# A change to a kernel

A Trainium2 kernel in Tile for eight cores. Each change is traced through the code before it is run; then its result is given, and at the end why.

## The inputs

From the reference program:

~~~python
D_MODEL = 1024
BATCH = 1
SEQ = 128
DEPTH = 2
DEC_BATCH = 1
DEC_SEQ = 256
PAST_LEN = 128
GRID_W = 64
N_HEADS = 8
N_KV_HEADS = 2
HEAD_DIM = 64
ATTN_W = N_HEADS * HEAD_DIM
KV_W = N_KV_HEADS * HEAD_DIM
POOL_WINDOWS = (2, 4, 8, 16)
POOL_GROUPS = len(POOL_WINDOWS)
POOL_GROUP_W = 128
POOL_W = POOL_GROUPS * POOL_GROUP_W
A_IN_W = ATTN_W + 2 * KV_W + POOL_W
MIX_W = ATTN_W + POOL_W
CONV_W = D_MODEL
CONV_K = 3
PEER_HEADS = 8
PEER_NKEYS = 128
PEER_EXPERTS = PEER_NKEYS * PEER_NKEYS
PEER_TOPK = 16
PEER_DK = 128
PEER_BLOCK = 128
Q_BLOCK = 128
ROPE_THETA = 10000.0
N_ATTN_LAYERS = (DEPTH + 1) // 2
N_CONV_LAYERS = DEPTH // 2
EPS = 1e-6
kernel_name = "hybrid_diffusion_attn_pool_conv_peer_step"
_drawn_inputs = setup_float32
def setup_float32(seed: int = 0) -> dict:
    key = jax.random.key(0)
    ks = jax.random.split(key, 24)
    def nrm(k, shape, s):
        return jax.random.normal(k, shape, jnp.float32) * s
    D = D_MODEL
    return {
        "x_prompt": nrm(ks[0], (BATCH, SEQ, D), 1.0),
        "x_sample": nrm(ks[1], (DEC_BATCH, DEC_SEQ, D), 1.0),
        "cache_k": nrm(ks[2], (DEC_BATCH, N_ATTN_LAYERS, PAST_LEN, N_KV_HEADS, HEAD_DIM), 1.0),
        "cache_v": nrm(ks[3], (DEC_BATCH, N_ATTN_LAYERS, PAST_LEN, N_KV_HEADS, HEAD_DIM), 1.0),
        "c": nrm(ks[4], (DEC_BATCH, D), 1.0),
        "c_ctx": nrm(ks[5], (D,), 1.0),
        "mod_w": nrm(ks[6], (DEPTH, D, 6 * D), 0.5 * D ** -0.5),
        "mod_b": nrm(ks[7], (DEPTH, 6 * D), 0.02),
        "norm1_g": 1.0 + nrm(ks[8], (DEPTH, D), 0.02),
        "norm2_g": 1.0 + nrm(ks[9], (DEPTH, D), 0.02),
        "a_in_w": nrm(ks[10], (N_ATTN_LAYERS, D, A_IN_W), D ** -0.5),
        "a_out_w": nrm(ks[11], (N_ATTN_LAYERS, MIX_W, D), MIX_W ** -0.5),
        "q_norm_g": 1.0 + nrm(ks[12], (N_ATTN_LAYERS, HEAD_DIM), 0.02),
        "k_norm_g": 1.0 + nrm(ks[13], (N_ATTN_LAYERS, HEAD_DIM), 0.02),
        "pool_w": nrm(ks[14], (N_ATTN_LAYERS, POOL_GROUPS, POOL_GROUP_W, POOL_GROUP_W), POOL_GROUP_W ** -0.5),
        "pool_scale": 0.5 + nrm(ks[15], (N_ATTN_LAYERS, POOL_W), 0.1),
        "c_in_w": nrm(ks[16], (N_CONV_LAYERS, D, 3 * CONV_W), D ** -0.5),
        "c_conv_w": nrm(ks[17], (N_CONV_LAYERS, CONV_K, CONV_W), CONV_K ** -0.5),
        "c_out_w": nrm(ks[18], (N_CONV_LAYERS, CONV_W, D), CONV_W ** -0.5),
        "peer_wq": nrm(ks[19], (DEPTH, D, PEER_HEADS * 2 * PEER_DK), D ** -0.5),
        "peer_subkeys": nrm(ks[20], (DEPTH, 2, PEER_NKEYS, PEER_DK), PEER_DK ** -0.5),
        "peer_u": nrm(ks[21], (DEPTH, PEER_EXPERTS, D), D ** -0.5),
        "peer_v": nrm(ks[22], (DEPTH, PEER_EXPERTS, D), 0.5),
        "final_g": 1.0 + nrm(ks[23], (D,), 0.02),
    }
def setup_float32(seed=0):
    import zlib
    import numpy as np
    out = dict(_drawn_inputs(seed))
    spreads = {}
    factors = {'cache_k': 3.857,
     'cache_v': 3.38,
     'norm1_g': 2.959,
     'norm2_g': 3.024,
     'q_norm_g': 8.0,
     'k_norm_g': 2.819,
     'final_g': 2.918}
    for name, (base, spread) in spreads.items():
        noise = np.random.default_rng([zlib.crc32(name.encode()), seed]).standard_normal(out[name].shape)
        drawn = base * np.exp(spread * noise) if base else spread * noise
        out[name] = __import__('jax').numpy.asarray(drawn.astype(out[name].dtype))
    for name, factor in factors.items():
        out[name] = (out[name] * factor).astype(out[name].dtype)
    return out
def setup_inputs():
    return {k: jnp.asarray(v).astype(jnp.bfloat16) for k, v in setup_float32(0).items()}
~~~

## The kernel

This version passes the check below. Parts that the changes do not touch are left out, as marked.

~~~python
import numpy as np
from concourse import mybir, bass
BF = mybir.dt.bfloat16
F32 = mybir.dt.float32
F16 = mybir.dt.float16
I32 = mybir.dt.int32
OP = mybir.AluOpType
AF = mybir.ActivationFunctionType
AX = mybir.AxisListType
SH = ("core_a", "core_b", "hbm")
GROUPS = [list(range(8))]
EPS = 1e-6
# ... lines 13 to 54 left out
    for g, win in enumerate((2, 4, 8, 16)):
# ... lines 56 to 63 left out
def _body(tc, ins, outs):
    nc = tc.nc
    V, S, P, T = nc.vector, nc.scalar, nc.gpsimd, nc.tensor
    pid = nc.partition_id()
    rope_c = nc.inline_tensor(_rope_tables(), "rope_tab")
    band_c = nc.inline_tensor(_bands(), "band_tab")
    NT = (16, 32)
    NA = (128, 256)
    A, B = 0, 1
# ... lines 73 to 81 left out
    def next_phase(outs_, n):
        if phase[0] is not None:
            phase[0].close()
        phase[0] = Phase(outs_, n) if n else None
    def exch(out, in_, **kw):
        sem = phase[0].sems.pop(0)
        inc = phase[0].cc.remote_dma_broadcast_einops(out, in_, remote_sem=sem, **kw)
        phase[0].cc.wait_inc(sem, inc, acquire=[out])
    def gate(dma, on):
        tc.add_manual_dep(dma.ins, on.ins.name,
                          mybir.DependencyInfo(mybir.DependencyClass.Sync, mybir.DependencyReason.DATA))
# ... lines 93 to 97 left out
    with tc.sbuf_pool(name="sb", bufs=1) as sb, \
# ... lines 99 to 101 left out
        def pt(shape, dt, tag, name):
            return ps.tile(shape, dt, tag=tag, name=name, bufs=banks[tag])
        one_a = sb.tile([128, 1], F32, name="one_a")
        V.memset(one_a[:], 0.0)
        warm = sb.tile([128, 1], F32, name="warm")
        crow = sb.tile([16, 128], BF, name="crow")
        nc.sync.dma_start(out=crow[0:8, :], in_=ins["c_ctx"].rearrange("(k p) -> k p", p=128))
        S.dma_start(out=crow[8:16, :], in_=ins["c"][0].rearrange("(k p) -> k p", p=128))
        S.activation(warm[:], one_a[:], AF.Exp)
        vrow = sb.tile([128, 128], BF, name="vrow")
        V.memset(vrow[:], 0.0)
        r0 = 0
# ... lines 114 to 120 stand in the diff
            n = len(t.shape)
            if n == 2:
                return t[:]
            names = " ".join("abcdef"[:n - 1])
            return t[:].rearrange(f"p {names} -> p ({names})")
        ma = {l: sb.tile([128, 8, 12], F32, name=f"ma{l}") for l in range(2)}
        mixr, halls, hks = {}, {}, {}
        def rx_mix(l):
# ... lines 129 to 138 stand in the diff
        next_phase([flat(ma[0])] + rx_mix(0) + rx_hall(0, 1) + rx_hk(0, B), 6)
# ... lines 140 to 150 stand in the diff
            r = []
            for c in range(3):
                mw = uvt(f"modw{l}_{c}")[:].rearrange("p (k c) -> p k c", k=8)
                nc.sync.dma_start(out=mw, in_=ins["mod_w"][l].rearrange("(k p) c -> p k c", p=128)[
                    :, :, c * 256:c * 256 + 256])
                r.append(mw)
            return r
        for t in (1, 2):
# ... lines 159 to 177 stand in the diff
        T.transpose(cp_[:], crow[:], ident[0:16, 0:16])
        cvec = sb.tile([128, 16], F32, name="cvec")
        V.tensor_copy(cvec[:], cp_[:])
        sg = sb.tile([128, 16], F32, name="sg")
        S.activation(sg[:], cvec[:], AF.Exp, scale=-1.0)
        V.tensor_scalar(sg[:], sg[:], 1.0, None, OP.add)
        V.reciprocal(sg[:], sg[:])
# ... lines 185 to 197 stand in the diff
            V.tensor_scalar(v[:], in_, n * EPS, None, OP.add)
            S.activation(v[:], v[:], AF.Sqrt)
            V.reciprocal(out, v[:])
        mods, late = {}, {}
        def modulation_mm(l, modw, mp, ms):
            for m in ms:
                for k in range(8):
                    T.matmul(mp[:, m, :], lhsT=modw[m // 2][:, k, (m % 2) * 128:(m % 2) * 128 + 128], rhs=sc[:, k, :],
                             start=(k == 0), stop=(k == 7))
        def modulation_x(l, mp):
            mine = sb.tile([128, 6, 2], F32, name=f"mine{l}")
            late["mine"] = V.tensor_tensor(mine[:], mp[:],
                            vcol("mod_b", 6 * l, 6 * l + 6).unsqueeze(2).to_broadcast([128, 6, 2]), OP.add)
            exch(ma[l][:], mine[:].rearrange("p m s -> p (m s)"), repeat="R p f -> S p R f")
        def modulation(l, modw):
            mp = pt([128, 6, 2], F32, "sc", f"mp{l}")
            modulation_mm(l, modw, mp, range(6))
            modulation_x(l, mp)
        def modulation_b(l):
            mv = ma[l][:].rearrange("p r (m s) -> p (r m) s", s=2).rearrange("p (t k) s -> p t k s", k=8)
            sca = sb.tile([128, 2, 8, 2], F32, name=f"sca{l}")
            for n, key in ((0, "n1"), (1, "n2")):
                i = V.scalar_tensor_tensor(sca[:, n], mv[:, 3 * n + 1], 1.0,
                                       vcol(key, 8 * l, 8 * l + 8).unsqueeze(2).to_broadcast([128, 8, 2]),
                                       OP.add, OP.mult)
            mods[l] = (mv, sca)
            return i
        def mvec(l, t, s):
            mv, sca = mods[l]
            src = sca[:, t // 3] if t % 3 == 1 else mv[:, t]
            return src[:, :, s:s + 1].to_broadcast([128, 8, NT[s]])
        preload(AF.Sqrt)
        ss = m0.tile([128, 3], F32, name="ss")
        rst = m0.tile([128, 3], F32, name="rst")
        xs = xt[:].bitcast(F16)
        win = m0.tile([128, 8, 320], BF, name="win")
# ... lines 234 to 244 stand in the diff
                hp = pt([128, 2, 384], F16, ("tr", "tr", "sc", "g")[k // 2], f"hp{k}")
            hps.append(hp[:, k % 2, :])
        mp0 = pt([128, 6, 2], F32, "sc", "mp0")
        for i, t in enumerate((1, 2, 0)):
            junk = m0.tile([128, 1024], BF, name="junk", tag="junk", bufs=2)
            S.activation(junk[:], xt[:, t, :], AF.Square, accum_out=ss[:, t:t + 1])
            rsq(rst[:, t:t + 1], ss[:, t:t + 1], 1024)
            V.tensor_scalar(xs[:, t, :], xt[:, t, :], rst[:, t:t + 1], None, OP.mult)
# ... lines 253 to 263 stand in the diff
        band = m0.tile([128, 640], F16, name="band")
        nc.sync.dma_start(out=band[:], in_=band_c[bass.ds(pid // 2, 1)].rearrange("a p f -> (a p) f"))
        poolw = m0.tile([128, 64], BF, name="poolw")
        nc.sync.dma_start(out=poolw[:], in_=ins["pool_w"][0, 0])
        pscb = m0.tile([128, 1], BF, name="pscb")
        nc.sync.dma_start(out=pscb[64:128, :], in_=ins["pool_scale"].rearrange("a p -> p a"))
        xo = m0.tile([48, 1024], BF, name="xo")
# ... lines 271 to 277 stand in the diff
        gs = m0.tile([128, 2, 2, 64], F32, name="gs")
        def gains():
            V.tensor_copy(gain[:, 0, :], gp[:, 0:64])
            V.tensor_scalar(gain[:, 1, :], gp[:, 64:128], 8.0, None, OP.mult)
            for t in range(2):
                P.tensor_tensor(gc[:, t], gain[:], rope[:, t, 0:1, :].to_broadcast([128, 2, 64]), OP.mult)
                for a in range(2):
                    g4 = gain[:, a].rearrange("p (s h f) -> p s h f", s=2, h=2)
                    o4 = gs[:, t, a].rearrange("p (s h f) -> p s h f", s=2, h=2)
                    r4 = rope[:, t, 1].rearrange("p (s h f) -> p s h f", s=2, h=2)
# ... lines 288 to 297 left out
        zps = {t: pt([128, 320], F32, "mm", f"zp{t}") for t in (1, 2, 0)}
# ... lines 299 to 305 left out
        for ts in ((1, 2), (0,)):
# ... lines 307 to 312 left out
        for o, cols in ((0, bass.ds(576 - kv * 64, 64)), (64, bass.ds(704 - kv * 64, 64))):
# ... lines 314 to 316 left out
        vh = m0.tile([128, 4, 64], F16, name="vh")
# ... lines 318 to 324 left out
        def u_units(l, engs):
            uts, uns = [], {}
            def load(c, on=None):
                un = sb.tile([128, 2, 1024], BF, name=f"un{l}_{c}", tag="un", bufs=3)
# ... lines 329 to 332 left out
            def unit(c, j, eng):
                if j == 0:
                    uts.append(uvt(f"ut{l}_{c}")[:].rearrange("p (j k e) -> p j k e", j=2, k=8))
                un, ut = uns[c], uts[c]
# ... lines 337 to 354 left out
        def scorew_units(l, wq, sk, eng):
            skT = sb.tile([128, 2, 128], BF, name=f"skT{l}", tag="skT")
            wqT = uvt(f"wqT{l}")[:].rearrange("p (a k e) -> p a k e", a=2, k=8)
            ws = sb.tile([128, 8, 256], F16, name=f"ws{l}", tag="ws")
            def copy(o, i):
                if eng == "V":
                    V.tensor_copy(o, i)
                else:
                    S.copy(o, i)
# ... lines 364 to 373 left out
            def wsu(k):
                wsp = pt([128, 2, 2, 128], F32, "tr", "wsp")
# ... lines 376 to 378 left out
                copy(ws[:, k:k + 2, :], wsp[:].rearrange("p j a e -> p j (a e)"))
            return [skt, lambda: wqt(0), lambda: wqt(1)] + [(lambda k=k: wsu(k)) for k in range(0, 8, 2)], ws
        def load_v(l, c, vts, on):
            vt = uvt(f"vt{l}_{c}")[:].rearrange("p (j d) -> p j d", j=2)
            gate(nc.sync.dma_start(out=vt, in_=ins["peer_v"][l, c * 256:c * 256 + 256].rearrange(
                "(j p) d -> p j d", p=128)), on)
# ... lines 385 to 391 stand in the diff
        uload(2)
        wo0 = sb.tile([128, 8, 1024], BF, name="wo0", tag="wo")
        for h in range(2):
            gate(nc.sync.dma_start(out=wo0[64 * h:64 * h + 64],
                                   in_=ins["a_out_w"][0, 512 * h:512 * h + 512].rearrange("(r p) d -> p r d", p=64)),
                 mod0_done)
        modw1 = []
        def load_modw1(c):
            mw = uvt(f"modw1_{c}")[:].rearrange("p (k c) -> p k c", k=8)
            gate(nc.sync.dma_start(out=mw, in_=ins["mod_w"][1].rearrange("(k p) c -> p k c", p=128)[
# ... lines 402 to 408 left out
        vts0, vts1 = [], []
        for_u0 = iter(uu0)
        def fill(it, n=1):
            for _ in range(n):
                f = next(it, None)
                if f:
                    f()
        sqs = m0.tile([128, 6, 64], F32, name="sqs")
        s7 = m0.tile([128, 6], F32, name="s7")
        r7 = m0.tile([128, 6], F32, name="r7")
        qk = m0.tile([128, 3, 2, 64], F32, name="qk")
        qh = m0.tile([128, 3, 2, 64], F16, name="qh")
# ... lines 421 to 442 stand in the diff
        for h in range(2):
            V.tensor_tensor(o6[:, :, h], q6[:, :, 1 - h], g6[:, :, h], OP.mult)
        V.tensor_tensor(qh[:, 1:3], t1[:], t2[:], OP.add)
        qT = m0.tile([64, 384], F16, name="qT")
        kT = m0.tile([64, 512], F16, name="kT")
        qkb = pt([64, 640], F16, "sc", "qkb")
        T.transpose(qkb[:, 512:640], ckh[:], identh[:])
        for t in (1, 2):
            T.transpose(qkb[:, t * 128 - 128:t * 128], qh[:, t, 0, :], identh[:])
# ... lines 452 to 457 stand in the diff
        qka = pt([64, 256], F16, "sc", "qka")
        mx = m0.tile([128, 3], F32, name="mx")
        zs = m0.tile([128, 3], F32, name="zs")
        pr = m0.tile([128, 3, 384], F16, name="pr")
        pT = m0.tile([128, 896], F16, name="pT")
        sps = {}
        def scores(t):
            ks, n = (0, 128) if t == 0 else (128, 384)
            sps[t] = sp = pt([128, 512], F32, "mm", "sp")
# ... lines 467 to 487 left out
        dp = pt([128, 384], F32, "g", "dp")
        T.matmul(dp[:, 0:128], lhsT=ph[:, 0, :], rhs=band[:, 0:128], start=True, stop=True)
        for kt in range(2):
            T.matmul(dp[:, 128:384], lhsT=ph[:, 1 + kt, :], rhs=band[:, 128 + kt * 256:384 + kt * 256],
# ... lines 492 to 504 stand in the diff
        S.activation(mixs[B][64:128], yp[64:128, 128:384].rearrange("p (s t) -> p s t", s=8), AF.Copy,
                     scale=psc[64:128, :])
        soft2(0)
        opb = pt([128, 256], F32, "mm", "opb")
        for kt in range(3):
            T.matmul(opb[0:64, :], lhsT=vh[:, 1 + kt, :], rhs=pT[:, 128 + kt * 256:384 + kt * 256],
                     start=(kt == 0), stop=(kt == 2))
        V.tensor_copy(mixs[B][0:64], opb[0:64, :].rearrange("p (s t) -> p s t", s=8))
        def mix_exch(s, m):
            exch(mixr[s][:], m[:], rearrange="R p S f -> S p R f")
# ... lines 515 to 525 left out
        xp_ = pt([128, 8, 48], BF, "sc", "xp_")
        for k in range(8):
            T.transpose(xp_[:, k, :], xo[:, k * 128:k * 128 + 128], ident[0:48, 0:48])
        x = {}
        off = (0, 16)
        def xtile(s, name):
            return sb.tile([128, 8, NT[s]], F32, name=f"x{name}{s}", tag=f"x{s}", bufs=2)
# ... lines 533 to 545 stand in the diff
            oys[s] = yp = pt([128, 8, NT[s]], F32, "g" if s == A else "sc", f"oy{s}")
            for d in range(8):
# ... lines 548 to 560 stand in the diff
            v = wk.tile([128, w], F32, name="rnv", tag=f"rnv{w}", bufs=1)
            y = wk.tile([128, w], F32, name="rny", tag=f"rny{w}", bufs=1)
            a = wk.tile([128, w], F32, name="rna", tag=f"rna{w}", bufs=1)
            V.tensor_scalar(v[:], in_, n * EPS, None, OP.add)
# ... lines 565 to 573 stand in the diff
            for k in range(8):
                T.matmul(np_[:], lhsT=ones[:], rhs=q[:, k, :], start=(k == 0), stop=(k == 7))
            r = wk.tile([128, n], F32, name="nr", tag=f"nr{s}")
            if newton:
                rsq_newton(r[:], np_[:], 1024, n)
# ... lines 579 to 592 stand in the diff
            hall[s] = halls[l, n, s]
            exch(hall[s][:], hs[:], repeat="R p k t -> S p k R t")
        rt = {}
        def score_mm(s, ws):
            rt[s] = []
            for t in range(NA[s] // 128):
                sp = pt([128, 256], F32, "sc", "rsp")
                for k in range(8):
# ... lines 601 to 610 stand in the diff
                                       iota[:], OP.bitwise_and, OP.bitwise_or)
                sv = wk.tile([128, 2, 16], F32, name="sv", tag="sv")
                se2 = wk.tile([128, 2, 128], F32, name="se2", tag="se2")
                for a in range(2):
                    V.max(sv[:, a, 0:8], se[:, a, :])
                for a in range(2):
# ... lines 617 to 622 stand in the diff
                V.tensor_scalar(ix[:, 1, :], sv[:, 1, :].bitcast(I32), 127, None, OP.bitwise_and)
                cd = wk.tile([128, 70], F32, name="cd", tag="cd")
                pay = wk.tile([128, 70], I32, name="pay", tag="pay")
                for src, dst, op in ((sv, cd, OP.add), (ix, pay, OP.bitwise_or)):
                    for a0, na, nb, o in ((0, 2, 16, 0), (2, 6, 5, 32), (8, 8, 1, 62)):
                        V.tensor_tensor(dst[:, o:o + na * nb].rearrange("p (a b) -> p a b", a=na),
                                        src[:, 0, a0:a0 + na].unsqueeze(2).to_broadcast([128, na, nb]),
                                        src[:, 1, 0:nb].unsqueeze(1).to_broadcast([128, na, nb]), op)
                ct = wk.tile([128, 70], F32, name="ct", tag="ct")
                V.tensor_scalar(ct[:], cd[:], cd[:, 0:1], -VAL_RANGE, OP.subtract, OP.max)
                ki = wk.tile([128, 70], I32, name="ki", tag="ki")
                V.tensor_scalar(ki[:], ct[:], VAL_RANGE, VAL_ONE * 2 ** VAL_BITS, OP.add, OP.mult)
                kf = wk.tile([128, 70], F32, name="kf", tag="kf")
                V.scalar_tensor_tensor(kf[:].bitcast(I32), ki[:], -(2 ** VAL_BITS), pay[:], OP.bitwise_and,
                                       OP.bitwise_or)
                kf2 = wk.tile([128, 70], F32, name="kf2", tag="kf2")
# ... lines 639 to 648 stand in the diff
            V.tensor_scalar(qv[:], ki16, VAL_BITS, None, OP.logical_shift_right)
            e = wk.tile([128, nt, 16], F32, name="e", tag=f"e{s}", bufs=1)
            th = wk.tile([128, nt, 16], F32, name="th", tag=f"th{s}", bufs=1)
            S.activation(th[:], qv[:], AF.Tanh, scale=0.5 / VAL_ONE, bias=nrange[:])
            V.tensor_scalar(dec[:, 0], ki16, 7, 127, OP.logical_shift_right, OP.bitwise_and)
            V.tensor_scalar(dec[:, 1], ki16, 127, None, OP.bitwise_and)
            tt = wk.tile([128, nt, 3, 16], F16, name="tt", tag=f"tt{s}", bufs=1)
            V.tensor_copy(tt[:, :, 0:2, :].rearrange("p t j k -> p j t k"), dec[:])
            V.tensor_scalar(e[:], th[:], -1.0, 1.0, OP.mult, OP.add)
            V.reciprocal(e[:], e[:])
            V.scalar_tensor_tensor(e[:], th[:], 1.0, e[:], OP.add, OP.mult)
            z = wk.tile([128, nt], F32, name="z", tag=f"z{s}", bufs=1)
            V.tensor_reduce(z[:], e[:], AX.X, OP.add)
            V.reciprocal(z[:], z[:])
            V.tensor_tensor(tt[:, :, 2, :], e[:], z[:].unsqueeze(2).to_broadcast([128, nt, 16]), OP.mult)
            rt[s] = tt
        def hk_exch(s, l):
            nt = NA[s] // 128
            tp = pt([48, NA[s]], F16, "tr", "tp")
            for t in range(nt):
                T.transpose(tp[:, t * 128:t * 128 + 128], rt[s][:, t].rearrange("p j k -> p (j k)"), identh[:])
            ts = wk.tile([48, NA[s]], F16, name="ts", tag=f"ts{s}", bufs=1)
            V.tensor_copy(ts[:], tp[:])
            exch(hks[s][:], ts[:], rearrange="R (j k) (S t) -> S (R k) j t", sizes=dict(k=16))
        oab = {}
        def onehot(s, c):
            oa = pp.tile([128, 128, 16], F16, name="oa", tag="oa", bufs=2)
            ob = pp.tile([128, 128, 16], F16, name="ob", tag="ob", bufs=2)
            def bc(j):
                return hks[s][:, j, c * 16:c * 16 + 16].unsqueeze(1).to_broadcast([128, 128, 16])
            V.tensor_tensor(ob[:], ramp[:], bc(1), OP.is_equal)
            V.tensor_tensor(oa[:], ramp[:], bc(0), OP.is_equal)
            V.tensor_tensor(oa[:], oa[:], bc(2), OP.mult)
            oab[s, c] = (oa, ob)
        gsds = {}
        def gate_mm(s, c, n4):
# ... lines 685 to 688 left out
            gp = pt([128, 4, 128], F32, "g", "gp")
# ... lines 690 to 693 left out
        def rx_gr(l):
            for s, c in ((B, 0), (B, 1), (A, 0)):
                grs[s, c] = pp.tile([128, 8, 16, 16], F16, name=f"gr{l}{s}{c}", tag="gr", bufs=3)
            return [flat(grs[k]) for k in ((B, 0), (B, 1), (A, 0))]
        def rx_y(l, s):
            yrs[s] = [sb.tile([128, 8, CD[s], NT[s]], F16, name=f"yr{l}{s}", tag=f"yr{s}", bufs=8 // CD[s])
                      for _ in range(8 // CD[s])]
            return [flat(t) for t in yrs[s]]
# ... lines 702 to 715 left out
        def wmul(s, c):
            sl = slice(c * 16, c * 16 + 16)
            for j in range(0, 16, 8):
                a = acts[s][:, j:j + 8, :, sl].rearrange("p j r n -> p r j n")
                V.tensor_tensor(a, a, grs[s, c][:, :, j:j + 8, :], OP.mult)
        yrs = {}
        CD = (4, 2)
        def v_step(s, vts, l):
            cur = {}
            cd = CD[s]
            def step(d):
# ... lines 727 to 730 left out
                vp = pt([128, NA[s]], F32, "mm", "vpp")
# ... lines 732 to 740 left out
        def ysum_mm(s, cs):
            if cs[0] == 0:
                yrs[s, "p"] = pt([128, 8, NT[s]], F32, "sc", f"ysum{s}")
            ysum = yrs[s, "p"]
            cd = CD[s]
            for c in cs:
                for r in range(8):
                    T.matmul(ysum[:, cd * c:cd * c + cd, :], lhsT=identh[:], rhs=yrs[s][c][:, r], start=(r == 0),
                             stop=(r == 7))
        def ysum_x(s, l):
            gated_add(s, l, 5, yrs[s, "p"][:], f"v{l}")
        nq = {}
# ... lines 753 to 764 left out
        S.copy(vo[:, 0, :], vh[:, 0, :])
        S.copy(ok[:], zpo[:, 0:64])
        S.activation(oks[:], zpo[:, 0:64], AF.Square, accum_out=so[:])
        outproj_x(B, 0)
        P.tensor_tensor(ko[:, 0, :], qk[:, 0, 1, :], gain[:, 1, :], OP.mult)
        rsq(so[:], so[:], 64)
        V.scalar_tensor_tensor(ko[:, 1, :], ok[:], so[:], gain[:, 1, :], OP.mult, OP.mult)
        outproj_mm(A, wo0, 0)
        norm_gather(B, 0, 1, *nq[B])
        outproj_x(A, 0)
        sw0[3]()
# ... lines 776 to 786 stand in the diff
        flush()
        load_cin(1)
        nc.sync.dma_start(out=outs[2][0, 0], in_=ko[:])
        nc.sync.dma_start(out=outs[3][0, 0], in_=vo[:])
        m0p.__exit__(None, None, None)
        ppp = tc.sbuf_pool(name="pp", bufs=1, reuse_waits="tile")
        pp = ppp.__enter__()
        wo1 = sb.tile([128, 8, 1024], BF, name="wo1", tag="wo")
        def load_wo1(q):
            gate(nc.sync.dma_start(out=wo1[:, 2 * q:2 * q + 2, :], in_=ins["c_out_w"][0].rearrange(
                "(r p) d -> p r d", p=128)[:, 2 * q:2 * q + 2, :]), last["i"])
        def gq(s, c, a, b):
            def f():
                for n4 in range(a, b):
                    gate_mm(s, c, n4)
                if b == 4:
                    gate_ex(s, c)
            return f
        def join(*ds):
            r = {}
            for d in ds:
                for i, f in d.items():
                    r.setdefault(i, []).extend(f)
            return r
# ... lines 811 to 832 stand in the diff
                    4: [gq(A, 0, 3, 4)], 6: [lambda: wmul(A, 0)]}
        def load_wq1():
            late["wq"] = scorew_load(1, last["i"])
        uu1, uts1, uload = u_units(1, "VSSVSVSVSSSSSSSS")
        uload1 = uload
        peer_u(0, uts0, ws0, vts0, for_u0, ({}, {
            2: [lambda: load_cin(2)], 8: [lambda: load_modw1(0)], 13: [lambda: load_modw1(1)],
        }))
        for_u1 = iter(uu1)
        late["sw"] = []
        def load_wq1b():
            load_wq1()
            sw, late["ws1"] = scorew_units(1, *late["wq"], "V")
            late["sw"] += sw
        def sw1():
            late["sw"].pop(0)()
        run(8, v_step(B, vts0, 0), join(a_gates(), {
            0: [lambda: load_modw1(2), load_wq1b],
# ... lines 851 to 862 stand in the diff
            3: [lambda: norm_gather(B, 1, 0, *nq[B])],
        })
        cps = {}
        def conv_mm(s):
            cps[s] = []
            for j in (1, 2, 0):
                cp = pt([128, NA[s]], F32, "mm", f"cp{j}")
# ... lines 870 to 873 left out
        def conv_rest(s):
# ... lines 875 to 881 left out
            V.tensor_scalar(cy[:], ups[:, 0:n], vcol("cw", 0, 1), None, OP.mult)
            V.scalar_tensor_tensor(cy[:], ups[:, 1:n + 1], vcol("cw", 1, 2), cy[:], OP.mult, OP.add)
            V.scalar_tensor_tensor(cy[:], ups[:, 2:n + 2], vcol("cw", 2, 3), cy[:], OP.mult, OP.add)
            mixc = sb.tile([128, 8, NT[s]], F16, name=f"mixc{s}", tag=f"mixs{s}")
            V.tensor_tensor(mixc[:], cps[s][2][:].rearrange("p (r t) -> p r t", r=8),
                            cy[:].rearrange("p (r t) -> p r t", r=8), OP.mult)
            mix_exch(s, mixc)
        conv_mm(B)
        conv_rest(B)
        ysum_mm(A, (0, 1))
        ysum_x(A, 0)
# ... lines 893 to 943 stand in the diff
~~~

## The check

Each version is built for the chip and then run in the instruction-level simulator with its race detector on. The run must end, and the outputs must be finite and agree with the reference within bounds. A version can fail by a data race, a semaphore race, a deadlock, NaN or inf, wrong values, a read of memory that it has not written, or a refusal by the build. The simulator fills memory that was never written with NaN and refuses most reads of bytes that still belong to an earlier tile. Tile gives a tile its slot at its first write; tiles of one tag take their slots in the order in which the code first writes them, while other ready work may be reordered; a deadlock over slots is found when the kernel is built. The race detector takes semaphore waits and drains, with what follows from them, as order. Queue order serves between TensorE's matmuls and transposes, except in the row-tile case below; on another engine it does not order a compute instruction's write after an earlier compute instruction's read, whatever the distance. It also counts as data races, when nothing orders them, two engines on one PSUM bank and 32-partition quadrant, reads included; two matmuls from different row tiles of one tiling mode into one bank and quadrant; and two Pool instructions in which different Q7 cores both read or both write the same 16 partitions, the cores being counted from each operand's start partition. A wait on an engine's compute instruction covers its earlier compute instructions. Most reads of SBUF or PSUM bytes last written under another tensor's name are refused, padding included.

## Change 1, to the kernel above

~~~diff
--- before.py
+++ after.py
@@ -114,7 +114,7 @@
         rows = {}
         def addrows(key, ap, n):
             nonlocal r0
-            S.dma_start(out=vrow[r0:r0 + n, :], in_=ap)
+            P.dma_start(out=vrow[r0:r0 + n, :], in_=ap)
             rows[key] = r0
             r0 += n
         def flat(t):
@@ -129,10 +129,10 @@
             for s in (B, A):
                 mixr[s] = sb.tile([128, 8, NT[s]], F16, name=f"mixr{l}{s}", tag=f"mixr{s}")
             return [flat(mixr[s]) for s in (B, A)]
-        def rx_hall(l, n):
-            for s in (B, A):
+        def rx_hall(l, n, ss=(B, A)):
+            for s in ss:
                 halls[l, n, s] = sb.tile([128, 8, 8, NT[s]], F16, name=f"hall{l}{n}{s}", tag=f"hall{n}{s}")
-            return [flat(halls[l, n, s]) for s in (B, A)]
+            return [flat(halls[l, n, s]) for s in ss]
         def rx_hk(l, s):
             hks[s] = sb.tile([128, 3, NT[s]], F16, name=f"hk{l}{s}", tag=f"hk{s}")
             return [flat(hks[s])]
@@ -140,11 +140,6 @@
         m0p = tc.sbuf_pool(name="m0", bufs=1)
         m0 = m0p.__enter__()
         xt = m0.tile([128, 3, 1024], BF, name="xt")
-        addrows("mod_b", ins["mod_b"].rearrange("l (m p) -> (l m) p", p=128), 12)
-        addrows("n1", ins["norm1_g"].rearrange("l (k p) -> (l k) p", p=128), 16)
-        addrows("n2", ins["norm2_g"].rearrange("l (k p) -> (l k) p", p=128), 16)
-        addrows("fg", ins["final_g"].rearrange("(k p) -> k p", p=128), 8)
-        addrows("cw", ins["c_conv_w"][0], 3)
         def uvt(name):
             return sb.tile([128, 2048], BF, name=name, tag="uv", bufs=16)
         def load_modw(l):
@@ -159,19 +154,28 @@
             nc.sync.dma_start(out=xt[:, t, :], in_=ins["x_sample"][0, t * 128 - 128:t * 128, :])
         nc.sync.dma_start(out=xt[:, 0, :], in_=ins["x_prompt"][0])
         modw0 = load_modw(0)
-        grow = m0.tile([1, 128], BF, name="grow")
-        S.dma_start(out=grow[:, 0:64], in_=ins["q_norm_g"][:, :])
-        S.dma_start(out=grow[:, 64:128], in_=ins["k_norm_g"][:, :])
         ident = sb.tile([128, 128], BF, name="ident")
         V.memset(ident[:], 0.0)
         P.affine_select(ident[:], ident[:], pattern=[[-1, 128]], compare_op=OP.not_equal, fill=1.0, base=0,
                         channel_multiplier=1)
+        addrows("mod_b", ins["mod_b"].rearrange("l (m p) -> (l m) p", p=128), 12)
+        addrows("n1", ins["norm1_g"].rearrange("l (k p) -> (l k) p", p=128), 16)
+        addrows("n2", ins["norm2_g"].rearrange("l (k p) -> (l k) p", p=128), 16)
+        addrows("fg", ins["final_g"].rearrange("(k p) -> k p", p=128), 8)
+        addrows("cw", ins["c_conv_w"][0], 3)
+        grow = m0.tile([1, 128], BF, name="grow")
+        P.dma_start(out=grow[:, 0:64], in_=ins["q_norm_g"][:, :])
+        P.dma_start(out=grow[:, 64:128], in_=ins["k_norm_g"][:, :])
         identh = sb.tile([128, 128], F16, name="identh")
         V.tensor_copy(identh[:], ident[:])
         ones = sb.tile([128, 128], BF, name="ones")
         V.memset(ones[:], 1.0)
         nrange = sb.tile([128, 1], F32, name="nrange")
         V.memset(nrange[:], -VAL_RANGE / 2)
+        def keep_warm(n):
+            wz = pt([128, 128], F32, "mm", "wz")
+            for _ in range(n):
+                T.matmul(wz[:], lhsT=ones[:], rhs=ones[:], start=True, stop=True)
         def preload(func):
             S.activation(warm[:], one_a[:], func)
         cp_ = pt([128, 16], BF, "tr", "cp_")
@@ -185,13 +189,9 @@
         sc = sb.tile([128, 8, 2], F16, name="sc")
         V.tensor_tensor(sc[:].rearrange("p k s -> p s k"), cvec[:].rearrange("p (s k) -> p s k", s=2),
                         sg[:].rearrange("p (s k) -> p s k", s=2), OP.mult)
-        vp = pt([128, 128], BF, "tr", "vp")
-        T.transpose(vp[:], vrow[:], ident[:])
         vec = sb.tile([128, 128], F32, name="vec")
-        V.tensor_copy(vec[:], vp[:])
         def vcol(key, a, b):
             return vec[:, rows[key] + a:rows[key] + b]
-        V.tensor_scalar(vec[:, rows["n1"]:rows["fg"] + 8], vec[:, rows["n1"]:rows["fg"] + 8], 32.0, None, OP.mult)
         def rsq(out, in_, n):
             w = in_.shape[-1]
             v = wk.tile([128, w], F32, name="rsv", tag=f"rsv{w}")
@@ -234,11 +234,11 @@
         wino = m0.tile([128, 8, 128], BF, name="wino")
         aw = ins["a_in_w"][0].rearrange("(k p) c -> p k c", p=128)
         kv = pid // 4
-        for o, cols in ((0, bass.ds(pid * 64, 64)), (64, bass.ds(kv * 64 + 512, 64))):
+        for o, cols in ((0, bass.ds(pid * 64, 64)), (64, bass.ds(kv * 64 + 512, 64)),
+                        (128, bass.ds(kv * 64 + 640, 64))):
             nc.sync.dma_start(out=win[:, :, o:o + 64], in_=aw[:, :, cols])
-        wz = pt([128, 128], F32, "mm", "wz")
-        for _ in range(16):
-            T.matmul(wz[:], lhsT=ones[:], rhs=ones[:], start=True, stop=True)
+        nc.sync.dma_start(out=win[:, :, 192:320], in_=aw[:, :, bass.ds(pid // 2 * 128 + 768, 128)])
+        keep_warm(16)
         hps = []
         for k in range(8):
             if k % 2 == 0:
@@ -253,11 +253,14 @@
             for k in range(8):
                 T.transpose(hps[k][:, t * 128:t * 128 + 128], xs[:, t, k * 128:k * 128 + 128], identh[:])
             modulation_mm(0, modw0, mp0, (2 * i, 2 * i + 1))
+        vp = pt([128, 128], BF, "mm", "vp")
+        T.transpose(vp[:], vrow[:], ident[:])
+        V.tensor_copy(vec[:], vp[:])
+        V.tensor_scalar(vec[:, rows["n1"]:rows["fg"] + 8], vec[:, rows["n1"]:rows["fg"] + 8], 32.0, None, OP.mult)
         modulation_x(0, mp0)
-        gate(nc.sync.dma_start(out=win[:, :, 128:192], in_=aw[:, :, bass.ds(kv * 64 + 640, 64)]), late["mine"])
-        nc.sync.dma_start(out=win[:, :, 192:320], in_=aw[:, :, bass.ds(pid // 2 * 128 + 768, 128)])
+        keep_warm(16)
         rope = m0.tile([128, 2, 2, 64], F32, name="rope")
-        nc.sync.dma_start(out=rope[:], in_=rope_c[:])
+        gate(nc.sync.dma_start(out=rope[:], in_=rope_c[:]), late["mine"])
         ckv = m0.tile([128, 2, 64], BF, name="ckv")
         nc.sync.dma_start(out=ckv[:, 0, :], in_=ins["cache_k"][0, 0, :, 0, :])
         nc.sync.dma_start(out=ckv[:, 1, :], in_=ins["cache_v"][0, 0, :, 0, :])
@@ -271,7 +274,7 @@
         nc.sync.dma_start(out=xo[0:16, :], in_=ins["x_prompt"][0, bass.ds(pid * 16, 16), :])
         nc.sync.dma_start(out=xo[16:48, :], in_=ins["x_sample"][0, bass.ds(pid * 32, 32), :])
         late["m0"] = modulation_b(0)
-        gp = pt([128, 128], F32, "sc", "gp")
+        gp = pt([128, 128], F32, "mm", "gp")
         T.matmul(gp[:], lhsT=ones[0:1, :], rhs=grow[:], start=True, stop=True)
         gain = m0.tile([128, 2, 64], F32, name="gain")
         gc = m0.tile([128, 2, 2, 64], F32, name="gc")
@@ -385,7 +388,7 @@
             vts += [vt[:, 0], vt[:, 1]]
         wq0, sk0 = scorew_load(0, mod0_done)
         sw0, ws0 = scorew_units(0, wq0, sk0, "S")
-        uu0, uts0, uload = u_units(0, "S")
+        uu0, uts0, uload = u_units(0, "SV" + "S" * 14)
         last = {"i": mod0_done}
         uload(0)
         uload(1)
@@ -421,22 +424,22 @@
         ph = m0.tile([128, 3, 128], F16, name="ph")
         t1 = m0.tile([128, 2, 2, 64], F32, name="t1")
         t2 = m0.tile([128, 2, 2, 64], F32, name="t2")
-        for t in (1, 2, 0):
-            S.activation(sqs[:, 2 * t:2 * t + 2].rearrange("p a d -> p (a d)"), zps[t][:, 0:128], AF.Square)
-        V.tensor_reduce(s7[:], sqs[:], AX.X, OP.add)
+        def sq(ts, a, b):
+            for t in ts:
+                S.activation(sqs[:, 2 * t:2 * t + 2].rearrange("p a d -> p (a d)"), zps[t][:, 0:128], AF.Square)
+            V.tensor_reduce(s7[:, a:b], sqs[:, a:b], AX.X, OP.add)
+            rsq(r7[:, a:b], s7[:, a:b], 64)
+        sq((1, 2), 2, 6)
         sw0[0]()
-        rsq(r7[:], s7[:], 64)
-        sw0[1]()
         def qn(t):
             V.tensor_tensor(qk[:, t], zps[t][:, 0:128].rearrange("p (a d) -> p a d", a=2),
                             r7[:, 2 * t:2 * t + 2].unsqueeze(2).to_broadcast([128, 2, 64]), OP.mult)
         qn(1)
         qn(2)
+        sq((0,), 0, 2)
         preload(AF.Exp)
-        for t in (1, 2, 0):
-            S.copy(ph[:, t, :], zps[t][:, 192:320])
-            S.copy(vh[:, t, :], zps[t][:, 128:192])
-        V.tensor_tensor(t1[:], qk[:, 1:3], gc[:], OP.mult)
+        sw0[1]()
+        P.tensor_tensor(t1[:], qk[:, 1:3], gc[:], OP.mult)
         q6 = qk[:, 1:3].rearrange("p t a (s h f) -> p (t a s) h f", s=2, h=2)
         g6 = gs[:].rearrange("p t a (s h f) -> p (t a s) h f", s=2, h=2)
         o6 = t2[:].rearrange("p t a (s h f) -> p (t a s) h f", s=2, h=2)
@@ -452,6 +455,9 @@
             T.transpose(qkb[:, t * 128 + 128:t * 128 + 256], qh[:, t, 1, :], identh[:])
         V.tensor_copy(qT[:, 128:384], qkb[:, 0:256])
         S.copy(kT[:, 128:512], qkb[:, 256:640])
+        for t in (1, 2, 0):
+            S.copy(ph[:, t, :], zps[t][:, 192:320])
+            S.copy(vh[:, t, :], zps[t][:, 128:192])
         sw0[2]()
         qn(0)
         V.tensor_tensor(qh[:, 0], qk[:, 0], gain[:], OP.mult)
@@ -492,13 +498,14 @@
                      start=(kt == 0), stop=(kt == 1))
         dT = m0.tile([128, 384], F16, name="dT")
         S.copy(dT[:], dp[:])
-        fill(for_u0, 1)
+        keep_warm(8)
         ptb = pt([128, 3, 256], F16, "sc", "ptb")
         for t in (1, 2):
             for kt in range(3):
                 T.transpose(ptb[:, kt, (t - 1) * 128:t * 128], pr[:, t, kt * 128:kt * 128 + 128], identh[:])
         V.tensor_copy(pT[:, 128:512], ptb[:].rearrange("p a b -> p (a b)")[:, 0:384])
         S.copy(pT[:, 512:896], ptb[:].rearrange("p a b -> p (a b)")[:, 384:768])
+        keep_warm(5)
         yp = pt([128, 384], F32, "g", "yp")
         T.matmul(yp[64:128, :], lhsT=poolw[:], rhs=dT[:], start=True, stop=True)
         mixs = {s: sb.tile([128, 8, NT[s]], F16, name=f"mixs{s}", tag=f"mixs{s}") for s in (B, A)}
@@ -533,13 +540,14 @@
         for s in (B, A):
             x[s] = xtile(s, "0")
             x0_done = V.tensor_copy(x[s][:], xp_[:, :, off[s]:off[s] + NT[s]])
+        fill(for_u0, 2)
         def ftile(s, name, dt=F32):
             return wk.tile([128, 8, NT[s]], dt, name=name, tag=f"{name}{s}", bufs=1)
-        def gated_add(s, l, t, src, name):
+        def gated_add(s, l, t, src, name, e=None):
             o = ftile(s, "go")
             V.tensor_tensor(o[:], src, mvec(l, t, s), OP.mult)
             xn = xtile(s, name)
-            V.tensor_tensor(xn[:], x[s][:], o[:], OP.add)
+            (e or V).tensor_tensor(xn[:], x[s][:], o[:], OP.add)
             x[s] = xn
         oys = {}
         def outproj_mm(s, wo, l):
@@ -548,13 +556,13 @@
                 for r in range(8):
                     T.matmul(yp[:, d, :], lhsT=wo[:, r, d * 128:d * 128 + 128], rhs=mixr[s][:, r, :], start=(r == 0),
                              stop=(r == 7))
-        def outproj_x(s, l):
-            gated_add(s, l, 2, oys[s][:], f"m{l}")
-            nq[s] = norm_a_l(s, l, 1)
-        def norm_a(s, gain_):
+        def outproj_x(s, l, e=None):
+            gated_add(s, l, 2, oys[s][:], f"m{l}", e)
+            nq[s] = norm_a_l(s, l, 1, e)
+        def norm_a(s, gain_, e=None):
             xa = ftile(s, "xa")
             q = ftile(s, "nq", BF)
-            V.tensor_tensor(q[:], x[s][:], x[s][:], OP.mult)
+            (e or V).tensor_tensor(q[:], x[s][:], x[s][:], OP.mult)
             P.tensor_tensor(xa[:], x[s][:], gain_, OP.mult)
             return xa, q
         def rsq_newton(out, in_, n, w):
@@ -565,9 +573,10 @@
             V.tensor_scalar(y[:].bitcast(I32), v[:].bitcast(I32), 1, None, OP.logical_shift_right)
             V.tensor_scalar(y[:].bitcast(I32), y[:].bitcast(I32), -1.0, float(0x5f3759df), OP.mult, OP.add)
             for i in range(3):
-                V.scalar_tensor_tensor(a[:], y[:], -0.5, y[:], OP.mult, OP.mult)
-                V.tensor_tensor(a[:], a[:], v[:], OP.mult)
-                V.scalar_tensor_tensor(out if i == 2 else y[:], a[:], 1.5, y[:], OP.add, OP.mult)
+                P.tensor_tensor(a[:], y[:], y[:], OP.mult)
+                P.tensor_tensor(a[:], a[:], v[:], OP.mult)
+                P.tensor_scalar(a[:], a[:], -0.5, 1.5, OP.mult, OP.add)
+                P.tensor_tensor(out if i == 2 else y[:], a[:], y[:], OP.mult)
         def norm_b(s, xa, q, out, shift, newton=False):
             n = NT[s]
             np_ = pt([128, n], F32, "g" if s == A else "sc", "np_")
@@ -579,14 +588,15 @@
             else:
                 rsq(r[:], np_[:], 1024)
             rb = r[:].unsqueeze(1).to_broadcast([128, 8, n])
+            e = P if newton else V
             if shift is None:
-                V.tensor_tensor(out, xa[:], rb, OP.mult)
+                e.tensor_tensor(out, xa[:], rb, OP.mult)
             else:
-                V.tensor_tensor(xa[:], xa[:], rb, OP.mult)
-                return V.tensor_tensor(out, xa[:], shift, OP.add)
+                e.tensor_tensor(xa[:], xa[:], rb, OP.mult)
+                return e.tensor_tensor(out, xa[:], shift, OP.add)
         hall = {}
-        def norm_a_l(s, l, n):
-            return norm_a(s, mvec(l, 3 * n + 1, s))
+        def norm_a_l(s, l, n, e=None):
+            return norm_a(s, mvec(l, 3 * n + 1, s), e)
         def norm_gather(s, l, n, xa, q, newton=False):
             hs = ftile(s, "hs", F16)
             last["i"] = norm_b(s, xa, q, hs[:], mvec(l, 3 * n, s), newton)
@@ -601,10 +611,12 @@
                     T.matmul(sp[:], lhsT=hall[s][:, k].rearrange("p r t -> p (r t)")[:, t * 128:t * 128 + 128],
                              rhs=ws[:, k, :], start=(k == 0), stop=(k == 7))
                 rt[s].append(sp)
+        tks = {}
         def topk(s):
-            nt = NA[s] // 128
-            K16 = wk.tile([128, nt, 16], F32, name="K16", tag=f"K16{s}", bufs=1)
-            for t in range(nt):
+            for t in range(NA[s] // 128):
+                topk_a(s, t)
+                topk_b(s, t)
+        def topk_a(s, t):
                 sp = rt[s][t]
                 se = wk.tile([128, 2, 128], F32, name="se", tag="se")
                 V.scalar_tensor_tensor(se[:].rearrange("p a e -> p (a e)").bitcast(I32), sp[:].bitcast(I32), -128,
@@ -617,6 +629,12 @@
                     V.match_replace(se2[:, a, :], sv[:, a, 0:8], se[:, a, :], -3.0e38)
                 for a in range(2):
                     V.max(sv[:, a, 8:16], se2[:, a, :])
+                tks[s, t] = sv
+        def topk_b(s, t):
+                sv = tks[s, t]
+                if t == 0:
+                    tks[s] = wk.tile([128, NA[s] // 128, 16], F32, name="K16", tag=f"K16{s}", bufs=1)
+                K16 = tks[s]
                 ix = wk.tile([128, 2, 16], I32, name="ix", tag="ix")
                 V.tensor_scalar(ix[:, 0, :], sv[:, 0, :].bitcast(I32), 127, 7, OP.bitwise_and,
                                 OP.logical_shift_left)
@@ -639,10 +657,9 @@
                 V.max(K16[:, t, 0:8], kf[:])
                 V.match_replace(kf2[:], K16[:, t, 0:8], kf[:], -1.0)
                 V.max(K16[:, t, 8:16], kf2[:])
-            rt[s] = K16
         def decode(s):
             nt = NA[s] // 128
-            K16 = rt[s]
+            K16 = tks[s]
             ki16 = K16[:].bitcast(I32)
             dec = wk.tile([128, 2, nt, 16], I32, name="dec", tag=f"dec{s}", bufs=1)
             qv = wk.tile([128, nt, 16], I32, name="qv", tag=f"qv{s}", bufs=1)
@@ -776,11 +793,12 @@
         sw0[4]()
         sw0[5]()
         sw0[6]()
+        keep_warm(20)
         norm_gather(A, 0, 1, *nq[A])
         preload(AF.Gelu)
         fill(for_u0, 1)
         flush()
-        fill(for_u0, 1)
+        keep_warm(8)
         score_mm(B, ws0)
         topk(B)
         fill(for_u0, 2)
@@ -811,22 +829,23 @@
         def gphase(l):
             if l == 0:
                 return rx_gr(0) + rx_hk(0, A) + rx_y(0, B) + [flat(ma[1])], 9
-            fas.update({s: sb.tile([NT[s], 8, 1024], BF, name=f"fa{s}", tag="wo") for s in (B,)})
-            return rx_gr(1) + rx_hk(1, A) + rx_y(1, B) + rx_y(1, A) + [flat(fas[B])], 11
-        fas = {}
+            fins.update({s: sb.tile([128, 8, 8, NT[s]], F16, name=f"fin{s}", tag=f"hall0{s}") for s in (B, A)})
+            return rx_hall(1, 1, (A,)) + rx_gr(1) + rx_hk(1, A) + rx_y(1, B) + rx_y(1, A) + [flat(fins[B]), flat(fins[A])], 13
+        fins = {}
         def peer_u(l, uts, ws, vts, units, extra):
             run(16, u_step(B, uts), join(extra[0], {
-                4: [lambda: score_mm(A, ws)],
-                5: [lambda: decode(B), lambda: topk(A)],
-                8: [lambda: hk_exch(B, l), lambda: next_phase(*gphase(l)), lambda: onehot(B, 0), lambda: onehot(B, 1)],
+                5: [lambda: decode(B)],
+                7: [lambda: hk_exch(B, l), lambda: next_phase(*gphase(l))],
+                9: [lambda: onehot(B, 0)],
+                11: [lambda: score_mm(A, ws), lambda: onehot(B, 1), lambda: topk(A)],
                 12: [gq(B, 0, 0, 1)], 13: [gq(B, 0, 1, 2)], 14: [gq(B, 0, 2, 3)], 15: [gq(B, 0, 3, 4)],
             }, {j: [lambda: fill(units)] for j in range(16)},
                 {2 * i: [lambda c=c: load_v(l, c, vts, last["i"])]
                  for i, c in enumerate(range(len(vts) // 2, 8))}))
             run(16, u_step(A, uts), join({
-                0: [gq(B, 1, 0, 1)], 2: [gq(B, 1, 1, 2)], 4: [gq(B, 1, 2, 3)], 6: [gq(B, 1, 3, 4)],
-                7: [lambda: decode(A)], 10: [lambda: hk_exch(A, l)],
-                12: [lambda: wmul(B, 0), lambda: wmul(B, 1), lambda: onehot(A, 0)],
+                1: [gq(B, 1, 0, 1)], 3: [gq(B, 1, 1, 2)], 5: [gq(B, 1, 2, 3)], 7: [gq(B, 1, 3, 4)],
+                10: [lambda: decode(A)], 13: [lambda: hk_exch(A, l), lambda: wmul(B, 0), lambda: wmul(B, 1),
+                                              lambda: onehot(A, 0)],
             }, extra[1]))
         def a_gates():
             return {0: [lambda: preload(AF.Sqrt)], 1: [gq(A, 0, 0, 1)], 2: [gq(A, 0, 1, 2)], 3: [gq(A, 0, 2, 3)],
@@ -851,12 +870,12 @@
             1: [lambda: uload1(0)],
             2: [lambda: uload1(1)],
             3: [lambda: load_wo1(0), sw1],
-            4: [lambda: load_wo1(1), lambda: modulation(1, modw1), sw1],
-            5: [lambda: load_wo1(2), sw1, lambda: fill(for_u1)],
-            6: [lambda: load_wo1(3), sw1, lambda: fill(for_u1), lambda: modulation_b(1)],
-            7: [sw1, lambda: fill(for_u1, 2), lambda: uload1(2)],
+            4: [lambda: load_wo1(1), sw1, lambda: fill(for_u1)],
+            5: [lambda: load_wo1(2), lambda: modulation(1, modw1), sw1, lambda: fill(for_u1)],
+            6: [lambda: load_wo1(3), sw1, lambda: fill(for_u1)],
+            7: [sw1, lambda: fill(for_u1), lambda: uload1(2), lambda: modulation_b(1)],
         }))
-        next_phase(rx_y(0, A) + rx_hall(1, 0) + rx_mix(1) + rx_hall(1, 1) + rx_hk(1, B), 9)
+        next_phase(rx_y(0, A) + rx_hall(1, 0) + rx_mix(1) + rx_hall(1, 1, (B,)) + rx_hk(1, B), 8)
         run(8, v_step(A, vts0, 0), {
             0: [lambda: ysum_mm(B, (0, 1, 2)), sw1, sw1],
             1: [lambda: ysum_mm(B, (3,)), lambda: ysum_x(B, 0), lambda: nq.update({B: norm_a_l(B, 1, 0)})],
@@ -893,51 +912,58 @@
         nq[A] = norm_a_l(A, 1, 0)
         fill(for_u1, 1)
         norm_gather(A, 1, 0, *nq[A])
+        keep_warm(10)
         outproj_mm(B, wo1, 1)
         outproj_x(B, 1)
         fill(for_u1, 1)
         flush()
+        keep_warm(8)
         norm_gather(B, 1, 1, *nq[B])
+        preload(AF.Gelu)
         conv_mm(A)
         conv_rest(A)
         flush()
         fill(for_u1, 3)
+        keep_warm(8)
         score_mm(B, late["ws1"])
-        outproj_mm(A, wo1, 1)
-        outproj_x(A, 1)
-        fill(for_u1, 2)
-        norm_gather(A, 1, 1, *nq[A])
-        preload(AF.Gelu)
         topk(B)
         flush()
-        peer_u(1, uts1, late["ws1"], vts1, for_u1, ({}, {}))
+        peer_u(1, uts1, late["ws1"], vts1, for_u1, ({
+            2: [lambda: outproj_mm(A, wo1, 1)], 6: [lambda: outproj_x(A, 1, P)],
+            8: [lambda: norm_gather(A, 1, 1, *nq[A], newton=True)]
+        }, {}))
         run(8, v_step(B, vts1, 1), a_gates())
         fss = {}
         def final_a(s):
             nq[s] = norm_a(s, vcol("fg", 0, 8).unsqueeze(2).to_broadcast([128, 8, NT[s]]))
         def final_b(s):
-            fn = ftile(s, "fn", BF)
-            norm_b(s, *nq[s], fn[:], None)
-            n = NT[s]
-            fp = pt([n, 1024], BF, "tr", "fp")
+            hs = ftile(s, "hs", F16)
+            norm_b(s, *nq[s], hs[:], None)
+            exch(fins[s][:], hs[:], repeat="R p k t -> S p k R t")
+        def final_t(s, t):
+            fp = pt([128, 1024], F16, "tr", "fp")
             for k in range(8):
-                T.transpose(fp[:, k * 128:k * 128 + 128], fn[:, k, :], ident[:])
-            fs = sb.tile([n, 1024], BF, name=f"fs{s}", tag="un", bufs=3)
-            V.tensor_copy(fs[:], fp[:])
-            if s == A:
-                fas[A] = sb.tile([n, 8, 1024], BF, name="faA", tag="wo")
-                next_phase([flat(fas[A])], 1)
-            fa = fas[s]
-            exch(fa[:], fs[:], repeat="R p f -> S p R f")
-            nc.sync.dma_start(out=outs[s][0].rearrange("(r t) d -> t r d", r=8), in_=fa[:])
+                T.transpose(fp[:, k * 128:k * 128 + 128],
+                            fins[s][:, k].rearrange("p r t -> p (r t)")[:, t * 128:t * 128 + 128], identh[:])
+            fs = sb.tile([128, 1024], BF, name=f"fs{s}", tag="un", bufs=3)
+            if t == 0:
+                S.copy(fs[:, 0:512], fp[:, 0:512])
+                V.tensor_copy(fs[:, 512:1024], fp[:, 512:1024])
+            else:
+                V.tensor_copy(fs[:], fp[:])
+            nc.sync.dma_start(out=outs[s][0, t * 128:t * 128 + 128, :], in_=fs[:])
         run(8, v_step(A, vts1, 1), {
             0: [lambda: ysum_mm(B, (0, 1, 2))],
             1: [lambda: ysum_mm(B, (3,)), lambda: ysum_x(B, 1), lambda: final_a(B)],
             3: [lambda: final_b(B)],
         })
-        ysum_mm(A, (0, 1))
+        ysum_mm(A, (0,))
+        final_t(B, 0)
+        final_t(B, 1)
+        ysum_mm(A, (1,))
         ysum_x(A, 1)
         final_a(A)
         final_b(A)
+        final_t(A, 0)
         next_phase([], 0)
         ppp.__exit__(None, None, None)
~~~

### Trace

1. Hunks in order.
   - `addrows` moves from the S queue to the P queue and, with `grow`, sits after `ident`.
   - `rx_hall` gains `ss`.
   - `keep_warm` is added (tag "mm", unread `wz`).
   - `vp` moves from "tr" to "mm", after the `hps` transposes; `vec` is filled there.
   - The `win` loads lose their gate and `rope` gains it. `gp` moves from "sc" to "mm".
   - `u_units(0)` gets a 16-letter engine string.
   - The `s7`/`r7` work is split, `t1` goes to P, and the `ph`/`vh` copies move later.
   - `fill` calls move; `gated_add`, `norm_a` and `norm_b` can use P; `rsq_newton` loops on P.
   - `topk` splits around `tks`.
   - The phases become 8 and 13 semaphores. `fins` replaces `fas`, and the `peer_u` slots are reshuffled.
   - A's second layer-1 norm moves into `peer_u`, and the final transposes change.

2. Constants. `vcol` reads `vec`, now written late. Is there an earlier reader? The first printed use is `modulation_x(0, mp0)`, which follows `V.tensor_copy(vec[:], vp[:])` and the scaling by 32. The rows are 12, 16, 16, 8, 3, so n1 to fg is the contiguous range 12 to 52, as before. `vrow` is zeroed by V first and filled by BF-to-BF DMAs, with no cast, legal from the Pool queue. The `grow` order is unchanged relative to its matmul. Closed.

3. Loads. `win` columns 0–64, 64–128, 128–192 and 192–320 are all written. With `kv` at most 1, the third source ends at 768, and the last at 3 * 128 + 896 = 1280. Can the `rope` gate lock the sync queue? `late["mine"]` needs `mp0`, `vec` and modw0, whose loads are issued before it or on P. No cycle.

4. PSUM "mm" early. First writes run `wz`, `vp`, `wz`, `gp`, `zp1`, `zp2`, `zp0`. The bank counts are left out, but three live `zps` show at least three unless a bank is reused between them. `wz` has no reader and frees after its matmuls; `vp` frees after one copy. `gp` frees when `gains()` has read it; that call is in left-out lines. Its V copies need only `gp`, so `zp0` waiting for that slot closes a cycle only if V work ahead of the copies needs `zp0`; no printed line shows such work.

5. Could `gp`, with one contraction row, race a `wz` in a reused bank? `wz` uses the full 128 rows, which is one row tile; `gp` sits in rows 0–31 of another mode. The row-tile rule is about different tiles of one mode, and the Trainium skill says MATMULs start and complete in program order. The residual risk is small.

6. Attention front. `sq((1, 2), 2, 6)` writes `sqs` slots 2–5, reduces 2:6 and fills `r7[:, 2:6]`; `qn(1)` reads 2:4 and `qn(2)` reads 4:6. `sq((0,), 0, 2)` fills 0:2 before `qn(0)`. `rsq` makes new tags rsv4 and rsv2 of a few bytes. `t1` on P reads `qk` and `gc`, both SBUF. `zps` are now held until the later S copies, but these precede `scores`, which takes the next "mm" tiles, apart from left-out lines. `ph` and `vh` have no printed reader in the gap.

7. `keep_warm(8)` after `dT`: could `sp` tiles block it? The exponentials for tiles 1 and 2 must produce `pr` before the `ptb` transposes that follow, and probably stand in left-out lines above. `opb` wanted the same tag slightly later. No printed cycle.

8. Unit counts. Before `peer_u(0)` the changed fills were 1 + 1 + 1 + 2 = 5; now 2 + 1 + 2 = 5. For layer 1, 1 + 1 + 2 in `v_step` becomes 1 + 1 + 1 + 1, then 1 + 1 + 3, so nine units stand ready and sixteen fills follow, one per step; step j stays behind unit 9 + j. `uload1(2)` comes after the fourth unit and before the fifth, which is the first needing chunk 2. `sw1` still pops seven times.

9. Semaphores. The middle phase uses y of A 2, hall(1,0) 2, mix 2, hall(1,1,B) 1, hk B 1: 8. The pops are two `v_step` groups, two gathers, two `mix_exch`, B's gather, and `hk_exch(B)` at step 7 before `next_phase`: 8. The last phase: hall A 1, gr 3, hk A 1, y B 8/2 = 4, y A 8/4 = 2, fins 2: 13. A's gather is at step 8, after the phase opens at step 7. All cores pop in one order.

10. Receive slots. `finB` and `finA` take tags hall0B and hall0A with the same shape and dtype as `halls[1,0,s]`; those are read by `conv_mm(B)` and `conv_mm(A)`, both emitted before `peer_u(1)`. hall1A was last read by layer 0's `score_mm(A)`. Phase internals are left out, but these buffers are passed to the phase as the others are.

11. `peer_u` order. `decode(B)` 5, `hk_exch(B)` 7, `onehot(B,0)` 9, `score_mm(A)` then `onehot(B,1)` then `topk(A)` 11, gates of B,0 at 12–15. In the A run gates of B,1 are at 1, 3, 5, 7; `decode(A)` 10; at 13 `hk_exch(A)`, both `wmul`, `onehot(A,0)`. The "oa"/"ob" tags have two slots: the third tile follows every reader of the first. For l = 1, `hall[A]` is set at step 8 and read at 11. "g" is `oyA` from 2 to 6, `np_` at 8, `gp` from 12: each reader precedes the next write.

12. `topk`. `tks[s]` is created at t = 0, filled per t, read by `decode`; `rt[s]` keeps the score list until `decode` replaces it with `tt`. Keys `s` and `(s, t)` do not clash. Nothing stale.

13. P operands. `gated_add` on P adds `x` and `o`, both SBUF; V does the PSUM multiply. `norm_a` squares SBUF. In `rsq_newton`, V reads `np_` and P sees only `a`, `y`, `v`, `out`, so the rule that GpSimd cannot touch PSUM is kept. The algebra y·(1.5 − 0.5·v·y²) is the old one. Does the fp32 rounding of the magic constant matter? It shifts the seed by some tens of units in the last place, which three steps remove. All operands start at partition 0, so each Q7 core stays on its own 16 partitions; Tile supplies the waits.

14. Final. Each core sends `hs` [128, 8, NT] to `fins` with r outside t, so column r·NT + t is the global token. `final_t` transposes 128 columns per k into `fp`, 1024 F16 = 2048 bytes, one bank, dtype matching. B has t = 0, 1; A has t = 0. Output rows t·128 onward are right. `un` holds three `fs` tiles. S and V both read `fp` at t = 0: a bank collision? Tile serializes two engines on one bank within a tensor, which closes it.

15. Split `ysum_mm(A, (0,))` then `(1,)` keeps one PSUM tile; the first half is complete before the second's start flag clears bits, and data stays. The V read comes after both.

16. `modulation(1)` at step 5 follows the modw1 loads; `modulation_b(1)` at step 7 precedes `norm_a_l(B, 1, 0)` in the next run, and the ma[1] exchange stays in its phase.

17. No fault was found. The riskiest new access is the remote write of `fins` into the hall0 slots; it closes on `conv_mm(A)` preceding `peer_u(1)`, and on the phase listing `flat(fins[B]), flat(fins[A])`. Behind it stand `gp` in "mm" and the unseen `gains()` call. The forecast is a pass.

Verdict before the run: it passes the check (chance of passing: 80 in 100).

### Result

The version passed the check.

## Why change 1 passed

A near version deadlocked:

~~~text
concourse.bass_interp.DeadlockException: Deadlock detected!
Tile vp_298 (needed by I-299, InstMatmult from kernel.py::257) is waiting for a slot of tag 'sc' of pool 'ps' (bufs=2); all of that tag's slots are held by hp4_202, mp0_204.
If the tiles on a line above must be live at the same time, raise bufs= for their tag or give some of them another tag.
Core 0, ins I-300, InstTensorCopy from kernel.py::258 deadlocked waiting for instruction I-299, InstMatmult from kernel.py::257 to complete in instruction I-300
Core 0, ins I-301, InstTensorScalarPtr from kernel.py::259 deadlocked waiting for instruction I-300, InstTensorCopy from kernel.py::258 to complete in instruction I-301
[cut]
~~~

From that version to this one:

~~~diff
--- before.py
+++ after.py
@@ -254,5 +254,5 @@
                 T.transpose(hps[k][:, t * 128:t * 128 + 128], xs[:, t, k * 128:k * 128 + 128], identh[:])
             modulation_mm(0, modw0, mp0, (2 * i, 2 * i + 1))
-        vp = pt([128, 128], BF, "sc", "vp")
+        vp = pt([128, 128], BF, "mm", "vp")
         T.transpose(vp[:], vrow[:], ident[:])
         V.tensor_copy(vec[:], vp[:])
@@ -275,5 +275,5 @@
         nc.sync.dma_start(out=xo[16:48, :], in_=ins["x_sample"][0, bass.ds(pid * 32, 32), :])
         late["m0"] = modulation_b(0)
-        gp = pt([128, 128], F32, "sc", "gp")
+        gp = pt([128, 128], F32, "mm", "gp")
         T.matmul(gp[:], lhsT=ones[0:1, :], rhs=grow[:], start=True, stop=True)
         gain = m0.tile([128, 2, 64], F32, name="gain")
~~~

The fragile place is where `vp` gets its PSUM slot. `vec` is now filled by `V.tensor_copy(vec[:], vp[:])` after the `hps` transposes, and `modulation_x(0, mp0)` adds `mp0` to `vcol("mod_b", ...)`, a slice of `vec`. So the printed reader of `mp0` cannot run until `vp` has been written and copied.

The near version put `vp` on "sc". Its message gives that tag 2 slots, held by `hp4_202` and `mp0_204`. `hp4` is on "sc" by `("tr", "tr", "sc", "g")[k // 2]`. `mp0` frees only after the add that waits for `vec`; `vec` waits for the copy the message names, which waits for the transpose that waits for a slot. That closes the cycle through `mp0`. The reader of `hp4` is left out, so the printed code does not show what it waits for; the message shows that `hp4` still holds the other slot.

`vp = pt([128, 128], BF, "mm", "vp")` prevents this. The earlier tile on "mm" is `wz`, which has no reader and frees after its matmuls, so `vp` waits for nothing that needs `vec`. The diff also moves `gp`, but the message does not name it, and `gp` was on "sc" in the kernel before the change, which passed. That kernel was safe from this cycle: `vp` was on "tr", and the code wrote and copied it before it made `hp4` or `mp0`.

That a tile takes its slot at its first write comes from the check's text. That it keeps the slot until its accessors finish is Tile's release rule, and the message shows two slots still held.

The trace in hindsight. The forecast was right. Step 10 goes beyond them in saying that hall1A was last read by layer 0's `score_mm(A)`: `u_step(A, uts)` runs after it in `peer_u`, and its lines are left out. The conclusion of step 10 stands, since all of layer 0's `peer_u` comes before the last phase. Steps 2, 3 and 4 came nearest: step 2 found the first reader of `vec` in `modulation_x(0, mp0)`, step 3 noted that `late["mine"]` needs both `mp0` and `vec`, and step 4 noted that `wz` has no reader and `vp` frees after one copy. None said that `mp0` stays held until `vec` exists, so the near fault was not seen, and step 17 ranked `fins` first instead. Steps 4, 6, 7, 10 and 11 lean on left-out lines: bank counts, `gains()`, the attention lines, the phase internals and `u_step`. The pass settles the slot doubts of steps 4 and 7 for this build. It says nothing about the chip for the row-tile question of step 5.

To carry over. When a PSUM tile's first write is moved later, list the tiles then holding its tag and check whether any of their last readers needs what the moved tile produces.
